# A change to a kernel

A Trainium2 kernel in Tile. Each change is traced through the code before it is run; then its result is given, and at the end why.

## The inputs

From the reference program:

~~~python
D_MODEL = 2048
BATCH = 1
SEQ = 512
DEPTH = 2
N_META = 16
CHUNK = 128
SUB = 16
EPS = 1e-6
RET_HEADS = 8
RET_DK = 128
RET_DV = 256
RET_QK = RET_HEADS * RET_DK
RET_W = RET_HEADS * RET_DV
ROPE_BASE = 10000.0
S5_W = 1024
S5_GH = 16
S5_G = S5_W // S5_GH
S5_P = 64
DT_MIN = 1e-3
DT_MAX = 1e-1
GLA_HEADS = 4
GLA_DK = 256
GLA_DV = 512
GLA_QK = GLA_HEADS * GLA_DK
GLA_W = GLA_HEADS * GLA_DV
GLA_RANK = 16
GLA_TAU = 16.0
IN_AB = 2 * RET_QK + 2 * RET_W + 2 * S5_W
OUT_AB = RET_W + S5_W
IN_C = 2 * GLA_QK + 2 * GLA_W + GLA_RANK
N_EVEN = (DEPTH + 1) // 2
N_ODD = DEPTH // 2
kernel_name = "hybrid_retention_s5_gla_meta"
_drawn_inputs = setup_inputs
def setup_inputs(seed: int = 0) -> dict:
    key = jax.random.key(seed)
    ks = jax.random.split(key, 24)
    f32 = jnp.float32
    def nrm(k, shape, scale):
        return jax.random.normal(k, shape, f32) * scale
    return {
        "x": nrm(ks[0], (BATCH, SEQ, D_MODEL), 1.0),
        "meta": nrm(ks[1], (N_META, D_MODEL), 1.0),
        "norm_ab_w": 1.0 + nrm(ks[2], (N_EVEN, D_MODEL), 0.02),
        "w_in_ab": nrm(ks[3], (N_EVEN, D_MODEL, IN_AB), D_MODEL ** -0.5),
        "ret_norm_w": 1.0 + nrm(ks[4], (N_EVEN, RET_W), 0.02),
        "s5_lam_re": -0.5 + nrm(ks[5], (N_EVEN, S5_G, S5_P), 0.01),
        "s5_lam_im": math.pi * jnp.arange(S5_P, dtype=f32) + nrm(ks[6], (N_EVEN, S5_G, S5_P), 0.01),
        "s5_log_dt": jax.random.uniform(ks[7], (N_EVEN, S5_G), f32, math.log(DT_MIN), math.log(DT_MAX)),
        "s5_b_re": nrm(ks[8], (N_EVEN, S5_G, S5_P, S5_GH), (2 * S5_GH) ** -0.5),
        "s5_b_im": nrm(ks[9], (N_EVEN, S5_G, S5_P, S5_GH), (2 * S5_GH) ** -0.5),
        "s5_c_re": nrm(ks[10], (N_EVEN, S5_G, S5_GH, S5_P), S5_P ** -0.5),
        "s5_c_im": nrm(ks[11], (N_EVEN, S5_G, S5_GH, S5_P), S5_P ** -0.5),
        "s5_d": nrm(ks[12], (N_EVEN, S5_W), 1.0),
        "s5_w_glu": nrm(ks[13], (N_EVEN, S5_W, S5_W), S5_W ** -0.5),
        "w_out_ab": nrm(ks[14], (N_EVEN, OUT_AB, D_MODEL), OUT_AB ** -0.5),
        "norm_c_w": 1.0 + nrm(ks[15], (N_ODD, D_MODEL), 0.02),
        "w_in_c": nrm(ks[16], (N_ODD, D_MODEL, IN_C), D_MODEL ** -0.5),
        "gla_w_gate": nrm(ks[17], (N_ODD, GLA_RANK, GLA_QK), GLA_RANK ** -0.5),
        "gla_b_gate": nrm(ks[18], (N_ODD, GLA_QK), 0.1),
        "gla_norm_w": 1.0 + nrm(ks[19], (N_ODD, GLA_W), 0.02),
        "w_out_c": nrm(ks[20], (N_ODD, GLA_W, D_MODEL), GLA_W ** -0.5),
        "final_norm_w": 1.0 + nrm(ks[21], (D_MODEL,), 0.02),
    }
def setup_inputs(seed=0):
    import zlib
    import numpy as np
    out = dict(_drawn_inputs(seed))
    spreads = {}
    factors = {'ret_norm_w': 5.05,
     's5_lam_re': 64.0,
     's5_lam_im': 38.4,
     's5_log_dt': 38.736,
     's5_b_re': 54.208,
     's5_b_im': 53.624,
     's5_c_re': 54.256,
     's5_c_im': 54.384,
     'norm_c_w': 2.833,
     'gla_b_gate': 2.754,
     'gla_norm_w': 18.443,
     'final_norm_w': 7.649}
    for name, (base, spread) in spreads.items():
        noise = np.random.default_rng([zlib.crc32(name.encode()), seed]).standard_normal(out[name].shape)
        drawn = base * np.exp(spread * noise) if base else spread * noise
        out[name] = __import__('jax').numpy.asarray(drawn.astype(out[name].dtype))
    for name, factor in factors.items():
        out[name] = (out[name] * factor).astype(out[name].dtype)
    return out
~~~

## The kernel

This version passes the check below. Parts that the changes do not touch are left out, as marked.

~~~python
import math
from contextlib import ExitStack
import numpy as np
import concourse.bass as bass
import concourse.tile as tile
from concourse import mybir
from concourse._compat import with_exitstack
F32 = mybir.dt.float32
F32R = mybir.dt.float32r
I32 = mybir.dt.int32
AF = mybir.ActivationFunctionType
ALU = mybir.AluOpType
AX = mybir.AxisListType
PSUM = bass.MemoryType.PSUM
DRAM = bass.MemoryType.DRAM
P = 128
D = 2048
KT = D // P
META = 16
SEQ = 512
L = META + SEQ
HALF = L // 2
NCH = SEQ // P
EPS = 1e-6
RH, RDK, RDV = 8, 128, 256
GH, GDK, GDV = 4, 256, 512
NG, GC, NP = 64, 16, 64
T = 8
NC8 = L // T
NPAIR = NG // 2
C_Q, C_K, C_V, C_ZA, C_U, C_ZB = 0, 1024, 2048, 4096, 6144, 7168
D_Q, D_K, D_V, D_Z, D_G = 0, 1024, 2048, 4096, 6144
MAGIC = 12582912.0
def host_tables():
    f = np.float32
    pos = np.arange(L, dtype=f)
    inv = np.power(f(10000.0), -np.arange(0, RDK, 2, dtype=f) / f(RDK)).astype(f)
    ang = (pos[:, None] * inv[None, :]).astype(f).astype(np.float64)
    c, s = np.cos(ang).T, np.sin(ang).T
    rope_c = np.concatenate([c, c], 0)
    rope_s = np.concatenate([-s, s], 0)
    lg = np.log1p(-np.exp2(-5.0 - np.arange(RH)))
    i = np.arange(P)
    qdec = np.exp(lg[:, None] * (i + 1.0))
    qdec = np.broadcast_to(qdec.reshape(1, RH * P), (P, RH * P))
    sc = RDK ** -0.5
    kinv = np.exp(-lg[None, :] * (i[:, None] + 1.0)) * sc
    kdec = np.exp(lg[None, :] * (P - 1.0 - i[:, None])) * sc
    kdecm = np.exp(lg[None, :] * (META - 1.0 - i[:, None])) * sc
    causal = (i[:, None] <= i[None, :]).astype(f)
    cst0 = np.concatenate([rope_c, rope_s, qdec, kinv, kdec, kdecm, causal], 1)
    ident = np.eye(P)
    hmask = (np.arange(GC)[None, :] == (i % GC)[:, None])
    levels = []
    for sz in (64, 32, 16, 8, 4, 2, 1):
        col = []
        for b in range(P // (2 * sz)):
            for u in range(sz):
                m = (i // (2 * sz) == b) & (i % (2 * sz) < sz)
                col.append(m)
        levels.append(np.stack(col, 1))
    cst1 = np.concatenate(levels + [np.eye(P)], 1)
    cst = np.concatenate([ident, hmask], 1)
    return {k: np.ascontiguousarray(v.astype(f)) for k, v in dict(cst=cst, cst0=cst0, cst1=cst1).items()}
@with_exitstack
def tile_hybrid(ctx: ExitStack, tc: tile.TileContext, d: dict, out: bass.AP, dbg=None):
    nc = tc.nc
    V, A, PE, G = nc.vector, nc.scalar, nc.tensor, nc.gpsimd
    SCE = G
    dma = nc.sync.dma_start
    dma2 = nc.sync.dma_start
    dmab = nc.gpsimd.dma_start
    es = ctx.enter_context
    cpool = es(tc.tile_pool(name="cpool", bufs=1, side="left"))
    wpool = es(tc.tile_pool(name="wpool", bufs=3, side="left"))
    xpool = es(tc.tile_pool(name="xpool", bufs=1, side="left"))
    dpool = es(tc.tile_pool(name="dpool", bufs=1, space=DRAM))
    psm = es(tc.tile_pool(name="psm", bufs=2, space=PSUM))
    psx = es(tc.tile_pool(name="psx", bufs=4, space=PSUM))
    def mx(name):
        return psx.tile([P, 512], F32, name=name, tag="mx")
    def tap(key, src, row0=None, n=None):
        if dbg is not None and key in dbg:
            dst = dbg[key]
            dma(dst if row0 is None else dst[row0:row0 + n], src)
    cst = cpool.tile([P, P + GC], F32, name="cst")
    ident = cst[:, :P]
    hmask = cst[:, P:P + GC]
    vrows = cpool.tile([104, P], F32, name="vrows")
    vec_src = [("norm_ab_w", 16), ("ret_norm_w", 16), ("norm_c_w", 16), ("gla_norm_w", 16),
               ("final_norm_w", 16), ("s5_d", 8), ("gla_b_gate", 8)]
    voff, r0 = {}, 0
    for nm, n in vec_src:
        src = d[nm]
        if len(src.shape) == 2:
            src = src.rearrange("o n -> (o n)")
        dmab(vrows[r0:r0 + n], src.rearrange("(k p) -> k p", p=P))
        voff[nm] = r0
        r0 += n
    NV = r0
    wv = cpool.tile([P, NV], F32, name="wv")
    def vec(nm, k):
        return wv[:, voff[nm] + k:voff[nm] + k + 1]
    rb = cpool.tile([P, L], F32, name="rb")
    def rsqrt(pool, ms, shape, np_, tag):
        v = pool.tile(shape, F32, name="rs_v", tag=tag + "v")
        V.tensor_scalar(v[:np_], ms, EPS, None, op0=ALU.add)
        y = pool.tile(shape, F32, name="rs_y", tag=tag + "y", bufs=2)
        V.tensor_scalar(y.bitcast(I32)[:np_], v.bitcast(I32)[:np_], -0.5, 1597463007.0, op0=ALU.mult, op1=ALU.add)
        for _ in range(3):
            t = pool.tile(shape, F32, name="rs_t", tag=tag + "t")
            V.scalar_tensor_tensor(t[:np_], y[:np_], -0.5, y[:np_], op0=ALU.mult, op1=ALU.mult)
            V.tensor_tensor(t[:np_], t[:np_], v[:np_], op=ALU.mult)
            y2 = pool.tile(shape, F32, name="rs_y", tag=tag + "y", bufs=2)
            V.scalar_tensor_tensor(y2[:np_], t[:np_], 1.5, y[:np_], op0=ALU.add, op1=ALU.mult)
            y = y2
        return y
    WPRI = 3000
    def panel_steps(res, wsrc, row0, col, xs, tok0=0, x0=None, cols=P):
        nk = len(xs)
        n = (L - tok0) // 2
        x0 = tok0 if x0 is None else x0
        acc = psm.tile([P, 2, 512], F32, name="acc", tag="mm")
        CK = 4
        def load(kc):
            with tc.high_priority(offset=WPRI):
                wr = wpool.tile([P, CK, P], F32, name="wr")
                r = row0 + kc * CK * P
                dma(wr[:, :, :cols], wsrc[r:r + CK * P, col:col + cols].rearrange("(k p) m -> p k m", p=P))
                wh = wpool.tile([P, CK, P], F32R, name="wh")
                wl = wpool.tile([P, CK, P], F32R, name="wl")
                if cols < P:
                    G.memset(wh.bitcast(F32), 0.0)
                    G.memset(wl.bitcast(F32), 0.0)
                A.copy(wh[:, :, :cols], wr[:, :, :cols])
                V.tensor_tensor(wl[:, :, :cols], wr[:, :, :cols], wh.bitcast(F32)[:, :, :cols], op=ALU.subtract)
            return wh, wl
        for kc in range(nk // CK):
            wh, wl = load(kc)
            for k in range(CK):
                kk = kc * CK + k
                xh, xl = xs[kk]
                for pi, (a, b) in enumerate(((wh, xh), (wh, xl), (wl, xh))):
                    for hf in range(2):
                        PE.matmul(acc[:, hf, :n], a[:, k, :], b[:, x0 + hf * n:x0 + (hf + 1) * n],
                                  start=(kk == 0 and pi == 0), stop=(kk == nk - 1 and pi == 2))
            yield
        res.append(acc[:, :, :n])
    def panel(*a, **kw):
        res = []
        for _ in panel_steps(res, *a, **kw):
            pass
        return res[0]
    def panel_pair(a, b):
        res = [], []
        for _ in zip(panel_steps(res[0], *a), panel_steps(res[1], *b), strict=True):
            pass
        return res[0][0], res[1][0]
    def early():
        return tc.high_priority(offset=WPRI)
    def halves(ap):
        return ap.rearrange("p (a b) -> p a b", a=2)
    xhl = [(xpool.tile([P, L], F32R, name=f"xh{k}"), xpool.tile([P, L], F32R, name=f"xl{k}")) for k in range(KT)]
    xT_d = dpool.tile([KT, P, L], F32, name="xT_d")
    NB = 6
    TB = L // NB
    r0a_cm = tc.tile_pool(name="r0a", bufs=1, side="right")
    r0a = r0a_cm.__enter__()
    cst0 = r0a.tile([P, 2 * L + RH * P + 3 * RH + P], F32, name="cst0")
    o0 = 2 * L
    ropc, rops = cst0[:, :L], cst0[:, L:2 * L]
    qdec = cst0[:, o0:o0 + RH * P].rearrange("p (h i) -> p h i", h=RH)
    o0 += RH * P
    kinv, kdec, kdecm = (cst0[:, o0 + j * RH:o0 + (j + 1) * RH] for j in range(3))
    causal = cst0[:, o0 + 3 * RH:o0 + 3 * RH + P]
    p0_cm = tc.tile_pool(name="p0", bufs=1, side="left")
    p0 = p0_cm.__enter__()
    xt = [p0.tile([TB, D], F32, name="xt", tag="xt", bufs=6) for t in range(NB)]
    NS = 2
    with tc.high_priority(offset=10 * WPRI):
        dma(cst, d["cst"])
        for q in range(NS):
            cs_ = slice(q * (D // NS), (q + 1) * (D // NS))
            for t in range(NB):
                if t == 0:
                    dma(xt[t][0:META, cs_], d["meta"][:, cs_])
                    dma(xt[t][META:TB, cs_], d["x"][0, 0:TB - META, cs_])
                else:
                    dma(xt[t][:, cs_], d["x"][0, t * TB - META:(t + 1) * TB - META, cs_])
    dma(cst0, d["cst0"])
    pv = mx("pv")
    PE.transpose(pv[:, :NV], vrows[:NV], ident[:NV, :NV])
    V.tensor_copy(wv, pv[:, :NV])
    ssq = cpool.tile([TB, NB], F32, name="ssq")
    for k in range(KT):
        for hf in range(2):
            pt = mx("pt")
            for j in range(3):
                PE.transpose(pt[:, j * TB:(j + 1) * TB], xt[hf * 3 + j][:, k * P:(k + 1) * P], ident[:TB, :TB])
            sl = slice(hf * HALF, (hf + 1) * HALF)
            xh, xl = xhl[k]
            A.activation(xh[:, sl], pt[:, :HALF], AF.Copy, scale=vec("norm_ab_w", k))
            V.scalar_tensor_tensor(xl[:, sl], pt[:, :HALF], vec("norm_ab_w", k), xh.bitcast(F32)[:, sl],
                                   op0=ALU.mult, op1=ALU.subtract)
            raw = p0.tile([P, HALF], F32, name="raw", tag="raw", bufs=8)
            if hf:
                V.tensor_copy(raw, pt[:, :HALF])
            else:
                A.copy(raw, pt[:, :HALF])
            dmab(xT_d[k, :, sl], raw)
    for t in range(NB):
        junk = p0.tile([TB, D], F32, name="junk", tag="junk", bufs=2)
        if t % 2:
            V.scalar_tensor_tensor(junk, xt[t], 1.0, xt[t], op0=ALU.mult, op1=ALU.mult, accum_out=ssq[:, t:t + 1])
        else:
            A.activation(junk, xt[t], AF.Square, accum_out=ssq[:, t:t + 1])
    V.tensor_scalar(ssq, ssq, 1.0 / D, None, op0=ALU.mult)
    rs = rsqrt(cpool, ssq, [TB, NB], TB, "rs0")
    pr = [mx("pr0"), mx("pr1")]
    for t in range(NB):
        rsb = p0.tile([TB, P], F32, name="rsb", tag="rsb", bufs=2)
        V.tensor_copy(rsb, rs[:, t:t + 1].to_broadcast([TB, P]))
        PE.matmul(pr[t // 3][:, (t % 3) * TB:(t % 3 + 1) * TB], rsb, ident[:TB, :TB], start=True, stop=True)
    for hf in range(2):
        V.tensor_copy(rb[:, hf * HALF:(hf + 1) * HALF], pr[hf][:, :HALF])
    p0_cm.__exit__(None, None, None)
    s5p_cm = tc.tile_pool(name="s5p", bufs=1, side="left")
    s5p = s5p_cm.__enter__()
    sb_cm = tc.tile_pool(name="sb", bufs=1, side="left")
    sb = sb_cm.__enter__()
    s5a_cm = tc.tile_pool(name="s5a", bufs=1, side="left")
    s5a = s5a_cm.__enter__()
    rbh = halves(rb)
    V.tensor_tensor(ropc, ropc, rb, op=ALU.mult)
    V.tensor_tensor(rops, rops, rb, op=ALU.mult)
    w_in = d["w_in_ab"][0]
    w_out = d["w_out_ab"][0]
    u_d = dpool.tile([NG * GC, T, NC8], F32, name="u_d")
    k_d = dpool.tile([NG * GC, T * GC], F32, name="k_d")
    y_d = dpool.tile([8, P, 8, NC8], F32, name="y_d")
    ca_d = dpool.tile([8, 2, P, 4, T * GC], F32, name="ca_d")
    x_d = dpool.tile([8, P, 2, 4, NC8], F32, name="x_d")
    yg_d = dpool.tile([8, P, L], F32, name="yg_d")
    U = s5a.tile([P, NG, NC8], F32, name="U")
    St = s5a.tile([P, 2, NPAIR, NC8], F32, name="St")
    def u_out(m, acc):
        ut = r0a.tile([P, T, NC8], F32, name="ut", tag="vf", bufs=3)
        with early():
            for hf in range(2):
                V.tensor_tensor(ut[:, :, hf * 33:(hf + 1) * 33].rearrange("p t c -> p c t"),
                                acc[:, hf, :].rearrange("p (c t) -> p c t", t=T),
                                rb[:, hf * HALF:(hf + 1) * HALF].rearrange("p (c t) -> p c t", t=T), op=ALU.mult)
            dma(u_d[m * P:(m + 1) * P], ut)
        if m % 4 == 3:
            gs = slice((m - 3) * 8, (m + 1) * 8)
            for t in range(T):
                dmab(U[t * GC:(t + 1) * GC, gs],
                     u_d[(m - 3) * P:(m + 1) * P, t, :].rearrange("(g h) c -> h g c", h=GC))
    a0, a1 = panel_pair((w_in, 0, C_U, xhl), (w_in, 0, C_U + P, xhl))
    u_out(0, a0)
    u_out(1, a1)
    af = sb.tile([P, 4, NPAIR], F32, name="af")
    pw = sb.tile([P, T + 1, 2, NPAIR], F32, name="pw")
    A2 = s5p.tile([P, 2, 2, NPAIR], F32, name="A2")
    bb = [sb.tile([P, NPAIR, GC], F32, name=f"bb{j}") for j in range(2)]
    CT = [sb.tile([P, NPAIR, GC], F32, name=f"CT{j}") for j in range(2)]
    NQ = 32
    cnt = [0]
    def sm(shape=None, dt=F32):
        cnt[0] += 1
        return sd.tile(shape or [NQ, P], dt, name="z", tag="z", bufs=12)
    sd_cm = tc.tile_pool(name="sd", bufs=1, side="right")
    sd = sd_cm.__enter__()
    lr = sd.tile([NQ, P], F32, name="lr")
    li = sd.tile([NQ, P], F32, name="li")
    ld = sd.tile([NQ, 2], F32, name="ld")
    dma(lr, d["s5_lam_re"][0].rearrange("(r g) p -> r (g p)", g=2))
    dma(li, d["s5_lam_im"][0].rearrange("(r g) p -> r (g p)", g=2))
    dma(ld, d["s5_log_dt"][0].rearrange("(r g) -> r g", g=2))
    def ts(o, i, s1, s2, op0, op1=None):
        if op1 is None:
            V.tensor_scalar(o, i, s1, None, op0=op0)
        else:
            V.tensor_scalar(o, i, s1, s2, op0=op0, op1=op1)
    def tt(o, a, b, op):
        V.tensor_tensor(o, a, b, op=op)
    def stt(o, a, s, b, op0, op1):
        V.scalar_tensor_tensor(o, a, s, b, op0=op0, op1=op1)
    def dexp(o, x, shape):
        xc, n, r, p, n1, n2 = (sm(shape) for _ in range(6))
        ts(xc, x, 89.0, -104.0, ALU.min, ALU.max)
        ts(n, xc, 1.4426950408889634, MAGIC, ALU.mult, ALU.add)
        ts(n, n, MAGIC, None, ALU.subtract)
        stt(r, n, -0.693145751953125, xc, ALU.mult, ALU.add)
        stt(r, n, -1.42860682030941723e-6, r, ALU.mult, ALU.add)
        ts(p, r, 1.0 / 5040, None, ALU.mult)
        for c in (720, 120, 24, 6, 2, 1):
            stt(p, p, 1.0 / c, r, ALU.add, ALU.mult)
        ts(p, p, 1.0, None, ALU.add)
        ts(n1, n, 0.5, MAGIC, ALU.mult, ALU.add)
        ts(n1, n1, MAGIC, None, ALU.subtract)
        tt(n2, n, n1, ALU.subtract)
        for q in (n1, n2):
            e = sm(shape, I32)
            ts(e, q, 127.0, 8388608.0, ALU.add, ALU.mult)
            tt(p if q is n1 else o, p, e.bitcast(F32), ALU.mult)
    dt = sm([NQ, 2])
    dexp(dt, ld, [NQ, 2])
    dtb = dt.unsqueeze(2).to_broadcast([NQ, 2, NP])
    def v2(ap):
        return ap.rearrange("r (g p) -> r g p", g=2)
    mag, th = sd.tile([NQ, P], F32, name="mag"), sm()
    tmp = sm()
    tt(v2(tmp), v2(lr), dtb, ALU.mult)
    tt(v2(th), v2(li), dtb, ALU.mult)
    tr = sd.tile([NQ, P], F32, name="tr")
    n = sm()
    ts(n, th, 0.15915494309189535, MAGIC, ALU.mult, ALU.add)
    ts(n, n, MAGIC, None, ALU.subtract)
    stt(tr, n, -6.28125, th, ALU.mult, ALU.add)
    stt(tr, n, -0.0019350051879882812, tr, ALU.mult, ALU.add)
    stt(tr, n, -3.0199157395e-7, tr, ALU.mult, ALU.add)
    ts(tr, tr, 3.1415925, -3.1415925, ALU.min, ALU.max)
    dexp(mag, tmp, [NQ, P])
    sn, hs = sd.tile([NQ, P], F32, name="sn"), sd.tile([NQ, P], F32, name="hs")
    A.activation(sn, tr, AF.Sin)
    A.activation(hs, tr, AF.Sin, scale=0.5)
    abf = sd.tile([NQ, 4, P], F32, name="abf")
    are, aim, fre, fim = (abf[:, j, :] for j in range(4))
    cs = sm()
    stt(cs, hs, -2.0, hs, ALU.mult, ALU.mult)
    ts(cs, cs, 1.0, None, ALU.add)
    tt(are, mag, cs, ALU.mult)
    tt(aim, mag, sn, ALU.mult)
    den, t1, t2, nr = sm(), sm(), sm(), sm()
    tt(den, lr, lr, ALU.mult)
    tt(t1, li, li, ALU.mult)
    tt(den, den, t1, ALU.add)
    V.reciprocal(den, den)
    ts(nr, are, 1.0, None, ALU.subtract)
    tt(t1, nr, lr, ALU.mult)
    tt(t2, aim, li, ALU.mult)
    tt(t1, t1, t2, ALU.add)
    tt(fre, t1, den, ALU.mult)
    t1, t2 = sm(), sm()
    tt(t1, aim, lr, ALU.mult)
    tt(t2, nr, li, ALU.mult)
    tt(t1, t1, t2, ALU.subtract)
    tt(fim, t1, den, ALU.mult)
    pa = mx("pa")
    for j in range(4):
        PE.transpose(pa[:, j * NQ:(j + 1) * NQ], abf[:, j, :], ident[:NQ, :NQ])
    V.tensor_copy(af, pa[:, :4 * NQ].rearrange("p (j r) -> p j r", j=4))
    V.memset(pw[:, 0, 0, :], 1.0)
    V.memset(pw[:, 0, 1, :], 0.0)
    V.tensor_copy(pw[:, 1], af[:, 0:2])
    def cmul(dst, a, b, n):
        bb = [b[:, j:j + 1, :].to_broadcast([P, n, NPAIR]) if n > 1 else b[:, j:j + 1, :] for j in range(2)]
        for j in range(2):
            q = sd.tile([P, 4, NPAIR], F32, name="cm", tag="cm", bufs=2)[:, :n]
            tt(q, a[:, :, 1, :], bb[1 - j], ALU.mult)
            tt(dst[:, :, j, :], a[:, :, 0, :], bb[j], ALU.mult)
            tt(dst[:, :, j, :], dst[:, :, j, :], q, ALU.add if j else ALU.subtract)
    cmul(pw[:, 2:3], pw[:, 1:2], pw[:, 1], 1)
    cmul(pw[:, 3:5], pw[:, 1:3], pw[:, 2], 2)
    cmul(pw[:, 5:9], pw[:, 1:5], pw[:, 4], 4)
    for j in range(2):
        V.tensor_copy(A2[:, 0, j], pw[:, T, 0])
    ts(A2[:, 1, 0], pw[:, T, 1], -1.0, None, ALU.mult)
    V.tensor_copy(A2[:, 1, 1], pw[:, T, 1])
    bt = [sd.tile([P, NPAIR, GC], F32, name="bt", tag="tmp", bufs=3) for j in range(2)]
    for j, nm in enumerate(("s5_b_re", "s5_b_im")):
        for g in range(2):
            dma2(bt[j][g * NP:(g + 1) * NP], d[nm][0].rearrange("(r g) p h -> g p r h", g=2)[g])
    frb = af[:, 2, :].unsqueeze(2).to_broadcast([P, NPAIR, GC])
    fib = af[:, 3, :].unsqueeze(2).to_broadcast([P, NPAIR, GC])
    for j in range(2):
        q = sd.tile([P, NPAIR, GC], F32, name="bq", tag="tmp", bufs=3)
        tt(q, bt[1 - j], fib, ALU.mult)
        tt(bb[j], bt[j], frb, ALU.mult)
        tt(bb[j], bb[j], q, ALU.add if j else ALU.subtract)
    for j, nm in enumerate(("s5_c_re", "s5_c_im")):
        csrc = d[nm][0].rearrange("(m g) h p -> m (g h) p", g=8)
        for mg in range(2):
            cl = sd.tile([P, 4, 2, NP], F32, name="cl", tag="tmp", bufs=3)
            dma2(cl[:, :, 0, :], csrc[mg * 4:mg * 4 + 4].rearrange("m q p -> q m p"))
            A.copy(cl[:, :, 1, :], cl[:, :, 0, :])
            pc = mx("pc")
            for m4 in range(4):
                PE.transpose(pc[:, m4 * P:(m4 + 1) * P], cl[:, m4].rearrange("p a b -> p (a b)"), ident)
            for g in range(2):
                src = pc.rearrange("p (r g h) -> p r g h", g=2, h=GC)
                A.copy(CT[j][g * NP:(g + 1) * NP, mg * 16:(mg + 1) * 16, :], src[g * NP:(g + 1) * NP, :, g, :])
    sd_cm.__exit__(None, None, None)
    s1_cm = tc.tile_pool(name="s1", bufs=1, side="right")
    s1 = s1_cm.__enter__()
    def pwv(j, ps_):
        v = pw[:, 0:T, j, ps_][:, ::-1, :]
        return v.rearrange("p n r -> p r n").unsqueeze(3).to_broadcast([P, 4, T, GC])
    PT = {}
    for b4 in range(8):
        ps_ = slice(b4 * 4, b4 * 4 + 4)
        for j in range(2):
            o = s1.tile([P, 4, T, GC], F32, name="p1", tag="big", bufs=3)
            q = s1.tile([P, 4, T, GC], F32, name="p1q", tag="tmp", bufs=1)
            bv = [bb[i][:, ps_, :].unsqueeze(2).to_broadcast([P, 4, T, GC]) for i in range(2)]
            tt(q, bv[1], pwv(1 - j, ps_), ALU.mult)
            tt(o, bv[0], pwv(j, ps_), ALU.mult)
            tt(o, o, q, ALU.add if j else ALU.subtract)
            pp = mx("pp")
            for r in range(4):
                PE.transpose(pp[:, r * P:(r + 1) * P], o[:, r].rearrange("p t h -> p (t h)"), ident)
            w = s1.tile([P, 4, P], F32, name="P1T", tag="P1T", bufs=16)
            A.copy(w, pp.rearrange("p (r q) -> p r q", r=4))
# ... lines 415 to 427 left out
    r0b_cm = tc.tile_pool(name="r0b", bufs=1, side="right")
    r0b = r0b_cm.__enter__()
    for c in range(1, NC8 - 1):
        prev = St[:, :, :, c - 1]
        q1 = s5p.tile([P, 2, NPAIR], F32, name="sc1", tag="sc", bufs=4)
        q2 = s5p.tile([P, 2, NPAIR], F32, name="sc2", tag="sc", bufs=4)
# ... lines 434 to 437 left out
    sk_cm = tc.tile_pool(name="sk", bufs=1, side="right")
    sk = sk_cm.__enter__()
    bbD = [[sk.tile([P, 4, 2, GC], F32, name=f"bbD{i}{j}") for j in range(2)] for i in range(2)]
# ... lines 441 to 443 left out
    for b4 in range(8):
        ps_ = slice(b4 * 4, b4 * 4 + 4)
        CA = []
        for j in range(2):
            o = sk.tile([P, 4, T + 1, GC], F32, name="CA", tag="CA", bufs=4)
            q = sk.tile([P, 4, T + 1, GC], F32, name="CAq", tag="tmp", bufs=1)
# ... lines 450 to 471 left out
        kt = sk.tile([P, T * GC], F32, name="kt", tag="kt", bufs=2)
        A.copy(kt, pk[:, :P])
        stt(kt[:, :GC], hmask, vec("s5_d", b4), pk[:, :GC], ALU.mult, ALU.add)
        dma2(k_d[b4 * P:(b4 + 1) * P], kt)
    sk_cm.__exit__(None, None, None)
    s2_cm = tc.tile_pool(name="s2", bufs=1, side="right")
    s2 = s2_cm.__enter__()
    NP3 = 2
    P3 = [s2.tile([P, 8, T * GC], F32, name=f"P3{j}") for j in range(NP3)]
    for q in P3:
        V.memset(q, 0.0)
    def s5_out():
        for b4 in range(8):
            ps_ = slice(b4 * 4, b4 * 4 + 4)
            dmab(x_d[b4].rearrange("q j r c -> q j (r c)"), St[:, :, ps_, :].rearrange("p j r c -> p j (r c)"))
        for b4 in range(8):
            p3 = P3[b4 % NP3]
# ... lines 489 to 491 left out
            ca = s2.tile([P, 2, 4, T * GC], F32, name="ca", tag="ca", bufs=NP3)
            xs = s2.tile([P, 2, 4, NC8], F32, name="xs", tag="xs", bufs=NP3)
# ... lines 494 to 496 left out
            for j in range(2):
                dmab(xs[j * NP:(j + 1) * NP].rearrange("p g r c -> p g (r c)"),
                     x_d[b4].rearrange("(g p) j r c -> j p g (r c)", g=2)[j])
            Y = s2.tile([P, 8, NC8], F32, name="Y", tag="Y", bufs=2)
# ... lines 501 to 507 left out
            for g in range(2):
                A.copy(Y.rearrange("p (r g) c -> p r g c", g=2)[:, :, g, :],
                       py[g][:, :4 * NC8].rearrange("p (r c) -> p r c", r=4))
            dmab(y_d[b4], Y)
    def out_proj(wsrc, row0, os, tok0=0, x0=0, after=None):
        for m in range(KT):
            acc = panel(wsrc, row0, m * P, os, tok0=tok0, x0=x0)
            hv = halves(h[m][:, tok0:])
            with early():
                tt(hv, acc, hv, ALU.add)
            if after is not None:
                after(m)
    def split(pool, src, n, tag, bufs, scale=None):
        oh = pool.tile([P, n], F32R, name="oh", tag=tag + "h", bufs=bufs)
        ol = pool.tile([P, n], F32R, name="ol", tag=tag + "l", bufs=bufs)
        A.copy(oh, src)
        tt(ol, src, oh.bitcast(F32), ALU.subtract)
        return oh, ol
    NF1 = 8
    def s5_gelu():
        for m in range(8):
            yt = fpool.tile([P, T, NC8], F32, name="yt", tag="f", bufs=NF1)
            for t in range(T):
                dma(yt[:, t, :], y_d[m, t * GC:(t + 1) * GC].rearrange("h g c -> g h c"))
            yg = fpool.tile([P, L], F32, name="yg", tag="f", bufs=NF1)
            A.activation(yg.rearrange("p (c t) -> p c t", t=T), yt.rearrange("p t c -> p c t"), AF.Gelu_apprx_tanh)
            dma(yg_d[m], yg)
    def rope(col, decay=None):
        acc = panel(w_in, 0, col, xhl)
        q = r0a.tile([P, L], F32, name="q", tag="qk", bufs=3)
        sw = r0a.tile([P, L], F32, name="sw", tag="vf", bufs=3)
# ... lines 539 to 544 left out
        if decay is not None:
            tt(q[:, :META], q[:, :META], decay[:, :META], ALU.mult)
            qc = q[:, META:].rearrange("p (c i) -> p c i", c=NCH)
            tt(qc, qc, decay.unsqueeze(1).to_broadcast([P, NCH, P]), ALU.mult)
        return q
    def toks(c):
        return slice(META + c * P, META + (c + 1) * P)
    lg = np.log1p(-np.exp2(-5.0 - np.arange(RH)))
    def ret_panels(hd):
        k_ = rope(C_K + hd * RDK)
        q_ = rope(C_Q + hd * RDK, qdec[:, hd, :])
        vt = r0b.tile([P, NCH, RDV], F32, name="vt", tag="vt", bufs=1)
        vtm = r0b.tile([META, RDV], F32, name="vtm", tag="vtm", bufs=1)
        for j in range(2):
            acc = panel(w_in, 0, C_V + hd * RDV + j * P, xhl)
            vf = r0a.tile([P, L], F32, name="vf", tag="vf", bufs=3)
# ... lines 561 to 563 left out
            for c in range(NCH):
                PE.transpose(pt[:, c * P:(c + 1) * P], vf[:, toks(c)], ident)
            A.copy(vt[:, :, j * P:(j + 1) * P], pt.rearrange("p (c f) -> p c f", c=NCH))
            pm = mx("pvm")
            PE.transpose(pm[:META, :P], vf[:, :META], ident)
            A.copy(vtm[:, j * P:(j + 1) * P], pm[:META, :P])
        sz = []
        for j in range(2):
            acc = panel(w_in, 0, C_ZA + hd * RDV + j * P, xhl)
            z = r0b.tile([P, L], F32, name="sz", tag="sz", bufs=3)
# ... lines 574 to 576 left out
            sz.append(z)
        return k_, q_, vt, vtm, sz
    def ret_mix(hd, k_, q_, vt, vtm, sz):
        kw = r0b.tile([P, NCH - 1, P], F32, name="kw", tag="kw", bufs=1)
        kwm = r0b.tile([META, P], F32, name="kwm", tag="kwm", bufs=1)
        pt = mx("pkt")
        for c in range(NCH - 1):
            PE.transpose(pt[:, c * P:(c + 1) * P], k_[:, toks(c)], ident)
        PE.transpose(pt[:META, 3 * P:4 * P], k_[:, :META], ident)
        A.activation(kw, pt[:, :3 * P].rearrange("p (c f) -> p c f", c=3), AF.Copy, scale=kdec[:, hd:hd + 1])
        A.activation(kwm, pt[:META, 3 * P:], AF.Copy, scale=kdecm[:META, hd:hd + 1])
        st = r0b.tile([P, NCH, P], F32, name="st", tag="st", bufs=2)
        stm = r0b.tile([META, META], F32, name="stm", tag="stm", bufs=1)
# ... lines 590 to 597 left out
        on = r0b.tile([P, NCH, RDV], F32, name="on", tag="on", bufs=1)
        onm = r0b.tile([META, RDV], F32, name="onm", tag="onm", bufs=1)
        sq = r0b.tile([P, NCH + 1], F32, name="sq", tag="sq", bufs=2)
# ... lines 601 to 604 left out
        S = None
        for c in range(NCH):
# ... lines 607 to 611 left out
            S2 = r0b.tile([P, RDV], F32, name="S", tag="S", bufs=2)
# ... lines 613 to 616 left out
            S = S2
# ... lines 618 to 621 left out
        jk = r0b.tile([P, RDV], F32, name="jk", tag="jk", bufs=1)
# ... lines 623 to 629 left out
        ts(onm, onm, rs[:META, NCH:], None, ALU.mult)
        return on, onm, sz
    def ret_fin(hd, O, on, onm, sz):
        for j in range(2):
            pt, pm = mx("pot"), mx("pom2")
            for c in range(NCH):
                PE.transpose(pt[:, c * P:(c + 1) * P], on[:, c, j * P:(j + 1) * P], ident)
            PE.transpose(pm[:, :META], onm[:, j * P:(j + 1) * P], ident[:META, :META])
            of = r0a.tile([P, L], F32, name="of", tag="vf", bufs=3)
            w_ = vec("ret_norm_w", hd * 2 + j)
            stt(of[:, META:], pt, w_, sz[j][:, META:], ALU.mult, ALU.mult)
            stt(of[:, :META], pm[:, :META], w_, sz[j][:, :META], ALU.mult, ALU.mult)
            tap("oaT", of, (hd * 2 + j) * P, P)
            O.append(split(opool, of, L, "O", 4))
# ... lines 644 to 653 left out
    hpool = es(tc.tile_pool(name="hpool", bufs=1, side="left"))
    h = []
    for k in range(KT):
        t = hpool.tile([P, L], F32, name=f"h{k}")
        dma(t, xT_d[k])
        h.append(t)
    opool_cm = tc.tile_pool(name="opool", bufs=1, side="left")
    opool = opool_cm.__enter__()
    fpool_cm = tc.tile_pool(name="fpool", bufs=1, side="left")
    fpool = fpool_cm.__enter__()
    O = []
    ret_fin(0, O, *m_0)
    cur = p_1
    for hd in range(1, RH):
# ... lines 668 to 671 left out
        if hd % 2 == 1 and hd < RH - 1:
            out_proj(w_out, (hd - 1) * RDV, O)
            O = []
# ... lines 675 to 679 left out
    r1p_cm = tc.tile_pool(name="r1p", bufs=1, side="right", reuse_waits="tile")
    r1p = r1p_cm.__enter__()
    yhl = []
    for m in range(8):
        yg = fpool.tile([P, L], F32, name="yg", tag="f", bufs=NF1)
        dma(yg, yg_d[m])
        yhl.append(split(r1p, yg, L, "y", 8))
    def glu(grp):
        res = []
        for m4 in range(4):
            m = grp * 4 + m4
            acc = panel(w_in, 0, C_ZB + m * P, xhl)
            z = fpool.tile([P, L], F32, name="zb", tag="f", bufs=NF1)
# ... lines 693 to 696 left out
        for m4 in range(4):
# ... lines 698 to 700 left out
            sg = fpool.tile([P, L], F32, name="sg", tag="f", bufs=NF1)
# ... lines 702 to 707 left out
            tap("obT", z, m * P, P)
        return res
    ob = glu(0)
    out_proj(*pend)
    O = [split(opool, z, L, "O", 4) for z in ob]
    ob = glu(1)
    out_proj(w_out, RDV * RH, O)
    O = [split(r1p, z, L, "O", 4) for z in ob]
    nw = None
    sqa = hpool.tile([P, L], F32, name="sqa")
    def finish(m):
        xh, xl = xhl[m]
        w_ = vec("norm_c_w", m)
        A.activation(xh, h[m], AF.Copy, scale=w_)
        stt(xl, h[m], w_, xh.bitcast(F32), ALU.mult, ALU.subtract)
        if m == 0:
            A.activation(sqa, h[m], AF.Square)
        else:
            s = fpool.tile([P, L], F32, name="s", tag="f", bufs=NF1)
            A.activation(s, h[m], AF.Square)
            G.tensor_tensor(sqa, sqa, s, op=ALU.add)
        tap("h1T", h[m], m * P, P)
# ... lines 730 to 733 left out
    if dbg is not None and dbg.get("stop") == "l0":
        return
    w_in = d["w_in_c"][0]
    w_out = d["w_out_c"][0]
    glow = hpool.tile([16, L], F32, name="glow")
    one = hpool.tile([P, 1], F32, name="one")
# ... lines 740 to 742 left out
    sq = hpool.tile([P, NCH + 1], F32, name="sq1")
# ... lines 744 to 750 left out
    gz_cm = tc.tile_pool(name="gz", bufs=1, side="right", reuse_waits="tile")
    gz = gz_cm.__enter__()
    rsb = gz.tile([P, NCH + 1, P], F32, name="rsb")
    V.tensor_copy(rsb, rs.unsqueeze(2).to_broadcast([P, NCH + 1, P]))
    pr, prm = mx("pr"), mx("prm")
    for c in range(NCH):
        PE.matmul(pr[:, c * P:(c + 1) * P], rsb[:, c, :], ident, start=True, stop=True)
    PE.matmul(prm[:, :META], rsb[:META, NCH, :], ident[:META, :META], start=True, stop=True)
    A.copy(rb[:, META:], pr)
    A.copy(rb[:, :META], prm[:, :META])
# ... lines 761 to 763 left out
    gp = es(tc.tile_pool(name="gp", bufs=1, side="right", reuse_waits="tile"))
    NL = 7
    cst1 = gp.tile([P, NL * 64 + P], F32, name="cst1")
# ... lines 767 to 769 left out
    def gt(name, tag, bufs, shape=None):
        return gp.tile(shape or [P, L], F32, name=name, tag=tag, bufs=bufs)
    rbm = halves(rb[:, META:])
    outstage = None
    for hd in range(GH):
# ... lines 775 to 777 left out
        for j in range(2):
# ... lines 779 to 782 left out
            for hf in range(2):
                sl = slice(hf * HALF, (hf + 1) * HALF)
                PE.matmul(px[hf][:, :HALF], wg[:, j * P:(j + 1) * P], glow[:, sl], start=True, stop=True)
                A.activation(e[:, sl], px[hf][:, :HALF], AF.Abs, bias=vec("gla_b_gate", f))
                ts(la[:, sl], px[hf][:, :HALF], vec("gla_b_gate", f), 0.0, ALU.add, ALU.min)
            A.activation(e, e, AF.Exp, scale=-1.0)
            A.activation(e, e, AF.Ln, bias=1.0)
# ... lines 790 to 829 left out
        def place(sz, lv, ps):
            nb = 64 // sz
            o = st.rearrange("p (c b two s) -> p c b two s", c=NCH, two=2, s=sz)[:, :, :, 1, :]
            m_ = lmask[lv].rearrange("p (b s) -> p b s", s=sz).unsqueeze(1).to_broadcast([P, NCH, nb, sz])
            V.copy_predicated(o, m_, ps[:, :NCH * 64].rearrange("p (c b s) -> p c b s", c=NCH, s=sz))
# ... lines 835 to 861 left out
        NK = META + (NCH - 1) * P
        for j in range(2):
# ... lines 864 to 875 left out
            for c in range(NCH - 1):
                PE.transpose(pt[:, c * P:(c + 1) * P], e[:, toks(c)], ident)
            PE.transpose(pt[:META, 3 * P:], e[:, :META], ident)
            A.copy(kwt[:, :, j * P:(j + 1) * P], pt[:, :3 * P].rearrange("p (c f) -> p c f", c=3))
            A.copy(kwm[:, j * P:(j + 1) * P], pt[:META, 3 * P:])
# ... lines 881 to 885 left out
        for j in range(4):
# ... lines 887 to 891 left out
            for c in range(NCH):
                PE.transpose(pt[:, c * P:(c + 1) * P], vf[:, toks(c)], ident)
            PE.transpose(pm[:META, :P], vf[:, :META], ident)
            A.copy(vt[:, :, j * P:(j + 1) * P], pt.rearrange("p (c f) -> p c f", c=NCH))
            A.copy(vtm[:, j * P:(j + 1) * P], pm[:META, :P])
# ... lines 897 to 905 left out
        S = []
# ... lines 907 to 935 left out
        O = []
        for j in range(4):
            pt = mx("pot")
            for c in range(NCH):
                PE.transpose(pt[:, c * P:(c + 1) * P], on[c][:, j * P:(j + 1) * P], ident)
            of = gt("of", "tmp", 9, [P, SEQ])
            stt(of, pt, vec("gla_norm_w", hd * 4 + j), zs[j], ALU.mult, ALU.mult)
            tap("ogT", of, (hd * 4 + j) * P, P)
            oh = gp.tile([P, SEQ], F32R, name="oh", tag="O", bufs=8)
            ol = gp.tile([P, SEQ], F32R, name="ol", tag="O", bufs=8)
# ... lines 946 to 949 left out
    ob = [gp.tile([P, D], F32, name=f"ob{c}", tag=f"ob{c}") for c in range(0)]
    def last(m):
        hv = h[m][:, META:]
        if m == 0:
            A.activation(sqa[:, META:], hv, AF.Square)
        else:
            s = gt("s", "tmp", 9, [P, SEQ])
            A.activation(s, hv, AF.Square)
            tt(sqa[:, META:], sqa[:, META:], s, ALU.add)
        A.activation(hv, hv, AF.Copy, scale=vec("final_norm_w", m))
    out_proj(w_out, (GH - 1) * GDV, outstage, tok0=META, after=last)
    pq = mx("pq")
# ... lines 962 to 966 left out
    for c in range(NCH):
        for f4 in range(4):
            pt = mx("pf")
            for f in range(4):
                PE.transpose(pt[:, f * P:(f + 1) * P], h[f4 * 4 + f][:, toks(c)], ident)
            o = gt("o", "tmp", 9, [P, 512])
            if f4 % 2:
# ... lines 974 to 977 left out
_INS = ["x", "meta", "norm_ab_w", "w_in_ab", "ret_norm_w", "s5_lam_re", "s5_lam_im", "s5_log_dt",
        "s5_b_re", "s5_b_im", "s5_c_re", "s5_c_im", "s5_d", "s5_w_glu", "w_out_ab",
        "norm_c_w", "w_in_c", "gla_w_gate", "gla_b_gate", "gla_norm_w", "w_out_c", "final_norm_w"]
def kernel(**inputs):
    import concourse.bacc as _bacc
# ... lines 983 to 987 left out
    for name, a in data.items():
        arrays[f"in_{name}_dram"] = a
        args[name] = nc.dram_tensor(f"in_{name}_dram", a.shape, mybir.dt.from_np(a.dtype), kind="ExternalInput").ap()
    out = nc.dram_tensor("out_dram", (1, SEQ, D), F32, kind="ExternalOutput").ap()
    with tile.TileContext(nc) as tc:
        tile_hybrid(tc, args, out)
    r = _run(nc, [arrays], core_ids=[0])
    return r.results[0]["out_dram"]
~~~

## The check

Each version is built for the chip and then run in the instruction-level simulator with its race detector on. The run must end, and the outputs must be finite and agree with the reference within bounds. A version can fail by a data race, a semaphore race, a deadlock, NaN or inf, wrong values, a read of memory that it has not written, or a refusal by the build. The simulator fills memory that was never written with NaN and refuses most reads of bytes that still belong to an earlier tile. Tile gives a tile its slot at its first write; tiles of one tag take their slots in the order in which the code first writes them, while other ready work may be reordered; a deadlock over slots is found when the kernel is built.

## Change 1, to the kernel above

~~~diff
--- before.py
+++ after.py
@@ -86,20 +86,13 @@
     cst = cpool.tile([P, P + GC], F32, name="cst")
     ident = cst[:, :P]
     hmask = cst[:, P:P + GC]
-    vrows = cpool.tile([104, P], F32, name="vrows")
-    vec_src = [("norm_ab_w", 16), ("ret_norm_w", 16), ("norm_c_w", 16), ("gla_norm_w", 16),
-               ("final_norm_w", 16), ("s5_d", 8), ("gla_b_gate", 8)]
-    voff, r0 = {}, 0
-    for nm, n in vec_src:
-        src = d[nm]
-        if len(src.shape) == 2:
-            src = src.rearrange("o n -> (o n)")
-        dmab(vrows[r0:r0 + n], src.rearrange("(k p) -> k p", p=P))
-        voff[nm] = r0
-        r0 += n
-    NV = r0
+    NV = 80
+    voff = {}
+    wv0 = cpool.tile([P, KT], F32, name="wv0")
     wv = cpool.tile([P, NV], F32, name="wv")
     def vec(nm, k):
+        if nm == "norm_ab_w":
+            return wv0[:, k:k + 1]
         return wv[:, voff[nm] + k:voff[nm] + k + 1]
     rb = cpool.tile([P, L], F32, name="rb")
     def rsqrt(pool, ms, shape, np_, tag):
@@ -175,6 +168,19 @@
     causal = cst0[:, o0 + 3 * RH:o0 + 3 * RH + P]
     p0_cm = tc.tile_pool(name="p0", bufs=1, side="left")
     p0 = p0_cm.__enter__()
+    vrow0 = p0.tile([KT, P], F32, name="vrow0")
+    A.dma_start(vrow0, d["norm_ab_w"].rearrange("o (k p) -> (o k) p", p=P))
+    vrows = p0.tile([88, P], F32, name="vrows")
+    vec_src = [("ret_norm_w", 16), ("norm_c_w", 16), ("gla_norm_w", 16),
+               ("final_norm_w", 16), ("s5_d", 8), ("gla_b_gate", 8)]
+    r0 = 0
+    for nm, n in vec_src:
+        src = d[nm]
+        if len(src.shape) == 2:
+            src = src.rearrange("o n -> (o n)")
+        dmab(vrows[r0:r0 + n], src.rearrange("(k p) -> k p", p=P))
+        voff[nm] = r0
+        r0 += n
     xt = [p0.tile([TB, D], F32, name="xt", tag="xt", bufs=6) for t in range(NB)]
     NS = 2
     with tc.high_priority(offset=10 * WPRI):
@@ -189,8 +195,8 @@
                     dma(xt[t][:, cs_], d["x"][0, t * TB - META:(t + 1) * TB - META, cs_])
     dma(cst0, d["cst0"])
     pv = mx("pv")
-    PE.transpose(pv[:, :NV], vrows[:NV], ident[:NV, :NV])
-    V.tensor_copy(wv, pv[:, :NV])
+    PE.transpose(pv[:, :KT], vrow0, ident[:KT, :KT])
+    V.tensor_copy(wv0, pv[:, :KT])
     ssq = cpool.tile([TB, NB], F32, name="ssq")
     for k in range(KT):
         for hf in range(2):
@@ -208,6 +214,9 @@
             else:
                 A.copy(raw, pt[:, :HALF])
             dmab(xT_d[k, :, sl], raw)
+    pv = mx("pv")
+    PE.transpose(pv[:, :NV], vrows[:NV], ident[:NV, :NV])
+    V.tensor_copy(wv, pv[:, :NV])
     for t in range(NB):
         junk = p0.tile([TB, D], F32, name="junk", tag="junk", bufs=2)
         if t % 2:
~~~

### Trace

**Step 1. Hunks.**
- Hunk 1, cpool: `vrows` [104, P] and its load loop are removed, `NV` becomes the constant 80, `voff` starts empty, and `wv0` [P, 16] is added. `wv` shrinks from 96 to 80 columns, and `vec` gains a branch for `norm_ab_w`.
- Hunk 2, p0: `vrow0` [16, 128] is loaded from `norm_ab_w` on the ScalarE queue. `vrows` [88, P] is loaded by six GpSimd DMAs, and `voff` is filled there.
- Hunk 3: the first `pv` (tag `mx`) now holds a 16-column transpose of `vrow0`, copied to `wv0`.
- Hunk 4: after the k loop a second `pv` (tag `mx`) holds the 80-column transpose of `vrows`, copied to `wv`.

**Step 2. Does the constant 80 match the loop?** Running r0 by hand: `ret_norm_w` 0..15, `norm_c_w` 16..31, `gla_norm_w` 32..47, `final_norm_w` 48..63, `s5_d` 64..71, `gla_b_gate` 72..79. The end value is 80, equal to `NV`. The largest index read is 72 + 7 = 79, inside `wv`. The old count was 96, and 96 - 16 = 80 agrees.

**Step 3. Are the unwritten rows of `vrows` read?** The tile has 88 rows and the DMAs write 0..79. The only printed reader is `PE.transpose(pv[:, :NV], vrows[:NV], ident[:NV, :NV])`, which takes rows 0..79 and an identity of 80 x 80. Rows 80..87 hold the NaN fill but never enter the contraction.

**Step 4. The new DMA.** `A.dma_start(vrow0, d["norm_ab_w"].rearrange("o (k p) -> (o k) p", p=P))`. The input shape is (1, 2048), giving o = 1, k = 16, p = 128. The strides are 2048, 128 and 1, so o and k merge: 2048 = 16 * 128. The result is [16, 128], the shape of `vrow0`. Could the wrapper hand over a one-dimensional array, which would break the pattern? The lines that build `data` are partly left out, but `d["w_in_ab"][0]` and `d["s5_lam_re"][0]` index a leading axis, so the leading axis is kept there, and the input has it here. F32 to F32 is no cast, so a ScalarE-issued DMA is legal: the Trainium skill's DMA page ties only casts and accumulates to GpSimd and names SP and ACT as the HWDGE issuers. No transpose is used.

**Step 5. Is the transpose of `vrow0` ordered and correct?** `vrow0[k, p]` is w[128k + p]. `PE.transpose(pv[:, :KT], vrow0, ident[:KT, :KT])` gives `pv[p, k]`, a [128, 16] output from [16, 128] with a 16 x 16 identity. `V.tensor_copy(wv0, pv[:, :KT])` fills all 16 columns in fp32 from PSUM, which VectorE may read. For k = 0, 7 and 15, `vec("norm_ab_w", k)` yields w[p], w[896 + p] and w[1920 + p]. That is what the old `wv` columns 0, 7 and 15 held. The DMA on the ACT queue and the matmul on PE are joined by the tile dependency on `vrow0`, and `ident` by that on `cst`; Tile generates the semaphores.

**Step 6. Who reads `wv` before its copy moved down?** Between the first `pv` and the second there is only the k loop. Its `vec` calls are both `vec("norm_ab_w", k)`, and the branch `return wv0[:, k:k + 1]` catches them before `voff` is looked up. So the missing `norm_ab_w` key raises nothing. The next printed readers are `vec("s5_d", b4)`, `vec("ret_norm_w", ...)`, `vec("norm_c_w", m)`, `vec("gla_b_gate", f)`, `vec("gla_norm_w", ...)` and `vec("final_norm_w", m)`, all issued after `V.tensor_copy(wv, pv[:, :NV])`. As `voff` is filled in p0 before any call, each key exists. `rsqrt` and the ssq loop do not touch `wv`. Scaling operands [P, 1] in SBUF stay legal in the same forms.

**Step 7. PSUM slots.** `psm` takes 2 x 2 banks and `psx` 4 banks, 8 in all. Order in `mx`: pv, then 32 `pt`, then pv, pr0, pr1. Trip k = 0: pv in slot 0, pt(0,0) in slot 1, pt(0,1) in slot 2. Trip k = 7: the two `pt` are tiles 15 and 16, each waiting for the slot of an earlier tile, whose readers are the activation, the subtract and the raw copy. Trip k = 15: tiles 31 and 32. The second pv is tile 33 and takes a slot that an earlier tile has freed. Its transpose waits for the six GpSimd DMAs, which depend on nothing in that ring. Then pr0 and pr1 follow as tiles 34 and 35, held together, with four slots. Could the second pv block something that it needs itself? `vrows` comes from DRAM inputs and `ident` from `cst`, so no cycle forms. Each `mx` tile has its own bank, so PE writing one while VectorE reads another touches different banks.

**Step 8. Lifetime of p0 tiles.** `vrow0` and `vrows` end at `p0_cm.__exit__`, and s5p, sb and s5a follow in that region. Their only readers are the two PE transposes, both traced before the exit. The release of each tile depends on all its accessors, so `U` or `St` landing on those bytes waits for the transpose. Is `wv0` or `wv`, which outlive p0, placed in it? No, both come from `cpool`.

**Step 9. Space.** p0 gains 512 + 512 bytes per partition while cpool loses 512 + 64 and gains 64. The phase holds xpool 67,584, wpool 18,432, p0 about 49,152 + 8,448 + 16,384 + 1,024 + 1,024 = 76,032, r0a about 21,600 and cpool near 4,000 bytes. That is about 187,600 against some 212,900 usable, far from the limit. In later phases the left side is smaller than before by cpool's reduction.

**Step 10. Neighbours on the queues.** The ACT DMA stands before ACT's first activation; a slot wait for `vrow0`, the first tile of its tag, cannot arise. On GpSimd the six loads precede the `xT_d` stores, with disjoint memory. On PE the second transpose sits between the last `pt` transposes and the `rsb` matmuls. On VectorE the added copy writes `wv` whole. The removed block's waits (loads to the transpose) reappear with the moved loads.

**Step 11. Names and tags.** `vrow0`, `vrows` and `wv0` are each one tile with their own name. The second `pv` rebinding happens after the first was copied. `r0` is a loop counter that no printed line reads later. Lines inside glu, ret_mix, ret_panels, rope and s5_out are partly left out; the printed parts only call `vec` by name.

**Step 12. Weighing.** No fault was met. The riskiest new access is the k loop's read of `wv0` through `vec`, closed by `V.tensor_copy(wv0, pv[:, :KT])` before the loop; the next is the late `wv`, closed by its copy before the first non-`norm_ab_w` read. The forecast is that the version builds and gives the same values.

Verdict before the run: it passes the check (chance of passing: 94 in 100).

### Result

The version passed the check.

## Why change 1 passed

A near version produced NaN or inf:

~~~text
NonfiniteError: pv_439 has 1024 nan elements, 9.090909090909092%
~~~

From that version to this one:

~~~diff
--- before.py
+++ after.py
@@ -87,5 +87,5 @@
     ident = cst[:, :P]
     hmask = cst[:, P:P + GC]
-    NV = 88
+    NV = 80
     voff = {}
     wv0 = cpool.tile([P, KT], F32, name="wv0")
~~~

The easiest place to break is the row count, which is now a constant set apart from the loop that fills the rows. `vrows = p0.tile([88, P], F32, name="vrows")` has 88 rows. The six loads write 16+16+16+16+8+8 = 80 of them, so rows 80..87 are never written. `NV = 80` keeps them out of `PE.transpose(pv[:, :NV], vrows[:NV], ident[:NV, :NV])` and out of the copy to `wv`.

The near version's only difference is `NV = 88`. It transposes all 88 rows: 8 unwritten rows times 128 columns is 1024 NaN elements, and 1024 of 128 x 88 = 11264 is 9.0909 per cent, exactly the message's figures for `pv_439`. The rule, that unwritten memory holds NaN, comes from the stated check. The message shows that the NaN is reported in the PSUM tile itself, although no printed `vec` call is seen to use columns 80..87.

The kernel before the change had the same slack: 104 rows, 96 written. There `NV = r0` took the count from the loop and protected it.

The second danger is a read of `wv` before its later copy. Both calls in the k loop ask for `norm_ab_w`, and `return wv0[:, k:k + 1]` serves them from `wv0`, which `V.tensor_copy(wv0, pv[:, :KT])` fills first.

On a chip. No chip run of this version is shown, and a pass in the simulator leaves that open.

The trace in hindsight. Steps 2 and 3 decided it: the loop ends at 80, `NV` is 80, and the only printed reader leaves out rows 80..87. The near version's 1024 NaN elements match those 8 rows times 128. Step 6 closed the moved read through the `vec` branch.

The tile numbers of step 7 recount correctly (first `pv` 0, `pt` 1 to 32, second `pv` 33), as does the p0 sum of 76,032 bytes.

Step 4 rested partly on left-out lines for the leading axis of `norm_ab_w`; the pass settles that the pattern builds and gives the right values. It also settles that no slot deadlock or lack of space arises in the build. Step 11 left the unseen lines open; the pass covers them in the simulator only.

To carry over. When a change replaces a running row count by a constant and the tile has more rows than its loads write, add up the loads and check that every read stops at that sum. When the fill of a shared vector table moves later, check which entries are read before the new place.
